# A change to a kernel

A Trainium2 kernel in raw Bass. Each change is traced through the code before it is run; then its result is given, and at the end why.

## The inputs

From the reference program:

~~~python
D_MODEL = 1024
BATCH = 1
SEQ = 256
DEPTH = 1
ATTN_HEADS = 8
ATTN_KV_HEADS = 2
ATTN_GROUP = ATTN_HEADS // ATTN_KV_HEADS
ATTN_HEAD_DIM = 64
ATTN_WIDTH = ATTN_HEADS * ATTN_HEAD_DIM
KV_WIDTH = ATTN_KV_HEADS * ATTN_HEAD_DIM
WINDOW = 128
ATTN_BLOCK = 128
HGRN_HEADS = 4
HGRN_DK = 128
HGRN_DV = 128
HGRN_WIDTH = HGRN_HEADS * HGRN_DK
HGRN_V_WIDTH = HGRN_HEADS * HGRN_DV
HGRN_CHUNK = 32
N_BRANCHES = 2
IN_WIDTH = ATTN_WIDTH + 2 * KV_WIDTH + 2 * HGRN_WIDTH + 2 * HGRN_V_WIDTH + N_BRANCHES * D_MODEL
PEER_HEADS = 8
PEER_N_KEYS = 128
PEER_N_EXPERTS = PEER_N_KEYS * PEER_N_KEYS
PEER_KEY_DIM = 128
PEER_TOPK = 16
PEER_TOKEN_BLOCK = 128
EPS = 1e-6
MASK_VALUE = -1e30
N_MEM = 256
D_MIX = D_MODEL
D_A = D_MIX // 4
D_B = D_MIX // 4
D_C = D_MIX // 2
H_A = 4
H_B = 4
H_C = 4
DH_A = D_A // H_A
DH_B = D_B // H_B
DH_C = D_C // H_C
CHUNK = 128
CONV_B = 31
CONV_C = 4
CONV_F = 3
N_XHEADS = 4
DH_X = D_MODEL // N_XHEADS
D_FF = ((8 * D_MODEL // 3 + 255) // 256) * 256
def setup_inputs(seed=0):
    out = dict(first_inputs(seed))
    for name, value in second_inputs(seed + 1).items():
        if name != "x":
            out[name + "_2"] = value
    return out
def setup_inputs(seed=0):
    import zlib
    import numpy as np
    out = dict(_drawn_inputs(seed))
    spreads = {}
    factors = {'hgrn_lb_logits': 3.351,
     'norm_mix_g_2': 2.989,
     'b_igate_2': 64.0,
     'ln_a_g_2': 8.0,
     'ln_a_b_2': 8.0,
     'conv_b_b_2': 4.061,
     'gn_b_g_2': 8.0,
     'gn_b_b_2': 8.0,
     'conv_c_b_2': 3.574,
     'hn_c_g_2': 7.824,
     'skip_c_2': 8.0,
     'norm_x_g_2': 8.0,
     'norm_mem_g_2': 8.0,
     'norm_ffn_g_2': 11.962,
     'conv_f_b_2': 17.227,
     'final_g_2': 7.844}
    for name, (base, spread) in spreads.items():
        noise = np.random.default_rng([zlib.crc32(name.encode()), seed]).standard_normal(out[name].shape)
        drawn = base * np.exp(spread * noise) if base else spread * noise
        out[name] = __import__('jax').numpy.asarray(drawn.astype(out[name].dtype))
    for name, factor in factors.items():
        out[name] = (out[name] * factor).astype(out[name].dtype)
    return out
~~~

## The kernel

This version passes the check below. Parts that the changes do not touch are left out, as marked.

~~~python
from contextlib import ExitStack
import numpy as np
import concourse.bass as bass
from concourse import mybir
ALU = mybir.AluOpType
ACT = mybir.ActivationFunctionType
F32 = mybir.dt.float32
F32R = mybir.dt.float32r
BF16 = mybir.dt.bfloat16
F16 = mybir.dt.float16
U32 = mybir.dt.uint32
I32 = mybir.dt.int32
AX = mybir.AxisListType.X
P = 128
D = 1024
T = 256
TB = 2
KD = D // P
DFF = 2816
EPS = 1e-6
# ... lines 21 to 23 left out
NRAW = 4
# ... lines 25 to 63 left out
def offsets(table):
    at, out = 0, {}
# ... lines 66 to 69 left out
KOFF, NKEEP = offsets(KEEP)
# ... lines 71 to 73 left out
BASE, NU = {}, 0
for _name, _k in STREAMS:
    BASE[_name] = NU
    NU += _k
def pair_table():
# ... lines 79 to 85 left out
    last, freed, first, n = [], [], {}, {"ev_act": 0, "ev_dve": 0}
    for name, a, b, size, by in stages:
        first[name] = len(last)
# ... lines 89 to 93 left out
PAIR_LAST, PAIR_FREED, PAIR = pair_table()
# ... lines 95 to 101 left out
def low_table():
    out, n = [], {"lo_dve": 0, "lo_pool": 0}
    for i in range(NU):
        by = "lo_pool" if on_pool(i) else "lo_dve"
        n[by] += 1
        out.append((by, n[by]))
    return out
LOW = low_table()
# ... lines 110 to 120 stand in the diff
hd_pe hd_act hd_dve hd_pool mask xv_ev cr_pe cr_act cr_dve
ff_a ff_c ff_g ff_h ff_lo
own_act own_dve own_pool zeros
""".split()
# ... lines 125 to 130 left out
class Side:
    def __init__(self):
        self.lists, self.marks = [[], [], [], []], set()
    def step(self, n=1):
        for _ in range(n):
            for z in self.lists:
                went = False
                while z and not went:
                    try:
                        next(z[0])
                        went = True
                    except StopIteration:
                        z.pop(0)
# ... lines 144 to 149 left out
def build(nc, x, mem, wdram, keep_d, con0_d, con1_d, con2_d, keys_d, w2c_d, gf_d, gf2_d, out):
    ctx = ExitStack()
    with ctx:
        def sb(name, n, dt=F32, c=ctx):
            return c.enter_context(nc.sbuf_tensor(name, [P, n], dt))
        def sem(name):
            return ctx.enter_context(nc.semaphore(name))
        banks = [ctx.enter_context(nc.psum_tensor(f"bank{i}", [P, 512], F32)) for i in range(8)]
# ... lines 158 to 161 left out
        xres = sb("xres", 2048)
        hTh = sb("hTh", 2048, F32R)
        hTl = sb("hTl", 2048, F32R)
        small = sb("small", 256)
# ... lines 166 to 198 left out
        def t3(ap, a):
            return ap.rearrange("p (a b) -> p a b", a=a)
        def t4(ap, a, b):
            return ap.rearrange("p (a b c) -> p a b c", a=a, b=b)
        def two(ap, n):
            return [t3(a, n) for a in ap]
# ... lines 205 to 214 left out
        K_ = pick(keep, 0, KOFF)
        ident = K_("ident")
        hTv = (t3(hTh[:, :], KD), t3(hTl[:, :], KD))
# ... lines 218 to 224 left out
        scr = a1(5632, 2048)
# ... lines 226 to 241 left out
        mrg = two(sub(R1, 2048, 4096), 8)
# ... lines 243 to 293 left out
        kT2 = t3(memx, 8)
# ... lines 295 to 333 left out
        oT2 = yT
        sx = small[:, 200:248]
        xs = A4[:, 2048:4096]
# ... lines 337 to 339 left out
        aF = two((R4[0][:, :], R4[1][:, :]), 22)
# ... lines 341 to 344 left out
        def pe_program(e):
            free = [None] * 8
            side, mid = Side(), Side()
            pair = [0]
            def use(b):
                if free[b]:
                    e.wait_ge(*free[b])
                free[b] = None
            def mm(o, l, r, st=True, sp_=True):
                return e.matmul(o, l, r, start=st, stop=sp_, skip_group_check=True)
            def three(o, a, b, start, stop):
                mm(o, a[0], b[0], start, False)
                mm(o, a[0], b[1], False, False)
                return mm(o, a[1], b[0], False, stop)
            def tr(o, i):
                k = i.shape[0]
                return e.transpose(o, i, ident[0:k, 0:k])
            def unit(i):
                by, n = LOW[i]
                e.wait_ge(s[by], n)
                return W(i)
            def spin(n, bk):
                use(bk)
                for _ in range(n):
                    mm(banks[bk][:, :], zero_b[:, :], zero_b[:, :].unsqueeze(1).to_broadcast([P, 4, P]))
            def norm_pe(j, src, bks=(0, 1, 2, 3), spins=(0, 0)):
                for b in range(TB):
                    if spins[b]:
                        spin(spins[b], 7)
# ... lines 374 to 393 stand in the diff
                    i = u0 + u
                    wv = [z.rearrange("p (n k c) -> p n k c", n=per, k=K) for z in unit(i)]
                    for j in range(per):
                        n = u * per + j
                        q = pair[0]
                        bk = 4 + q % 3
                        if n % 2 == 0:
                            use(bk)
                        for k in range(K):
                            if n == 0 and first:
                                first(k)
                            ins = three(banks[bk][:, (n % 2) * 256:(n % 2 + 1) * 256], [z[:, j, k, :] for z in wv],
                                        [z[:, k, :] for z in src], k == 0, k == K - 1)
                            if 2 * (j * K + k + 1) == KD:
                                mid.step()
                        if n % 2:
                            by, n_ev = PAIR_FREED[q]
                            free[bk] = (s[by], n_ev)
                            pair[0] += 1
                    ins.then_inc(s["w"], 1)
# ... lines 414 to 420 stand in the diff
                        k = u * per + kk
                        for h in range(nh) if half is None else (half,):
                            if k == 0:
                                use(bks[b * nh + h])
                            ins = three(banks[bks[b * nh + h]][:, :], [z[:, k, b * P:(b + 1) * P] for z in src],
                                        [z[:, kk, h * 512:(h + 1) * 512] for z in wv], k == 0, k == K - 1)
                    return ins
                units = K // per
                for u in range(units - 2 if pair else units):
                    ready(u * per)
                    wv = [t3(z, per) for z in unit(u0 + u)]
                    block(u, 0, wv)
                    block(u, 1, wv).then_inc(s["w"], 1)
                    side.step()
                if not pair:
                    return
                ready((units - 2) * per)
                ready((units - 1) * per)
                wa = [t3(z, per) for z in unit(u0 + units - 2)]
                wb = [t3(z, per) for z in unit(u0 + units - 1)]
                block(units - 2, 0, wa)
                block(units - 1, 0, wb).then_inc(s["acc0"], 1)
# ... lines 443 to 450 stand in the diff
                side.step()
            def attention(blk):
                nk, Sv, Ev, Bv, pTv = att_views(blk)
                a0, d0 = (0, 4)[blk], (0, 8)[blk]
                e.wait_ge(s["ev_act"], 3)
# ... lines 456 to 498 left out
            def hgrn_inner(z):
                e.wait_ge(s["hg_dve"], 12)
                bk = (7, 3)[z]
# ... lines 502 to 576 left out
            def gates(half):
                o1 = t4(oh1[:, :], OP, P)
                o2 = og[:, :].rearrange("p (m j i r) -> p m j i r", m=OP, j=2, r=2)
                for g in range(T // OB):
                    G = 32 * half + g
                    bk = gate_bank(half, g)
# ... lines 583 to 737 left out
            def cross():
                for h2 in range(2):
                    while pair[0] - PAIR["w_xq"] < 2 * (h2 + 1):
                        yield
                    for b in range(TB):
                        e.wait_ge(s["ev_act"], PAIR_FREED[PAIR["w_xq"] + 2 * h2 + 1][1])
# ... lines 744 to 772 left out
                        free[i] = (s["cr_dve"], 6 * h2 + 5 + i)
                        side.marks.add(f"o{h}")
                    yield
# ... lines 776 to 783 stand in the diff
            wv = [t3(z, KD) for z in unit(i)]
            for k in range(KD):
                ins = three(banks[6][:, 0:256], [z[:, k, :] for z in wv], [z[:, k, :] for z in hTv], k == 0, k == KD - 1)
            ins.then_inc(s["w"], 1)
            wv = [t3(z, KD) for z in unit(i + 1)]
# ... lines 789 to 799 left out
            lin_A(BASE["w_in_hi"], hTv, KD, 512, (5, 6), lambda k: None, False)
            free[5], free[6] = (s["hi_ev"], 1), (s["hi_ev"], 2)
            lin_T(BASE["w_in_g"], 16, hTv, KD)
            e.wait_ge(s["at_dve"], 16)
            lin_T(BASE["w_ap"], 4, yaT, 4)
# ... lines 805 to 815 stand in the diff
                for g in range(4):
                    use(g)
                    for q in range(4):
# ... lines 819 to 829 left out
            for n in range(128):
# ... lines 831 to 835 left out
                wv = [unit(BASE["v"] + m) for m in both]
# ... lines 837 to 849 left out
                else:
                    ins.then_inc(s["acc0"], 1)
# ... lines 852 to 873 left out
            for i in range(2):
                wv = [t3(z, 4) for z in unit(BASE["w2_v"] + i)]
# ... lines 876 to 882 left out
            by, n_ev = PAIR_FREED[pair[0]]
# ... lines 884 to 888 left out
            for i in range(2):
                bks = ((4, 5), (6, 7))[i]
# ... lines 891 to 905 left out
            lin_T(BASE["w_xk2"], 2, mT, KD)
            side.drain()
            side.lists[0].append(cross())
            lin_T(BASE["w_xq"], 8, hTv, KD, normed(4))
            def head_ready(k):
# ... lines 911 to 922 stand in the diff
            own = Own(s["own_act"])
            def act(o, i, func, **kw):
                return e.activation(o, i, func, **kw)
            def hi(i):
                if i >= NU:
                    return
                e.wait_ge(s_raw[i % NRAW], 16 * (i // NRAW + 1))
                if i >= NSPL:
                    e.wait_ge(s["w"], i - NSPL + 1)
                act(W(i)[0], raw[i % NRAW][:, :], ACT.Copy).then_inc(s["hi"], 1)
            def squares(src, scratch, b, h):
                o = b * D + h * 512
                act(scratch[:, o:o + 512], src[:, o:o + 512], ACT.Square, scale=float(D ** -0.5),
                    accum_out=small[:, 4 * b + h:4 * b + h + 1]).then_inc(s["n_sq"], 1)
            def residual_squares(r, scratch, blocks=range(TB)):
                for b in blocks:
# ... lines 939 to 944 stand in the diff
                    k = 2 * k2 + kk
                    act(dst[0][:, k, :], banks[bks[k2]][:, kk * 256:(kk + 1) * 256], ACT.Copy,
                        scale=K_(gname, k, k + 1)).then_inc(s["n_hi"], 1)
            def lin_T(u0, units, evict, after=None, per=1, steps=(1,)):
                for u in range(units):
                    i = u0 + u
                    hi(i + 2)
                    if (u + 1) * per % 2 == 0:
                        q = pair[0]
                        e.wait_ge(s["w"], i + 1)
                        evict((u + 1) * per - 2, t3(banks[4 + q % 3][:, :], 2))
                        pair[0] += 1
                    if after:
                        after(u)
                    side.step(steps[(i + 1) % len(steps)])
            def lin_A(u0, units, per=1, ready=None, hold=False, pair=True):
                for u in range(units):
                    if ready:
                        ready(u * per)
                    if not (hold and u == units - 1):
                        hi(u0 + u + 2)
                    if not pair or u != units - 2:
                        side.step()
# ... lines 968 to 1140 left out
            def mixer_c():
# ... lines 1142 to 1151 left out
                for q, dst in enumerate([qTm, kTm]):
                    for j in range(2):
                        e.wait_ge(s["mc_pe"], 2 * q + j + 1)
                        act(dst[:, 2 * j:2 * j + 2, :], t3(banks[2 * q + j][:, :], 2), ACT.Copy,
                            scale=float(np.float32(P ** -0.5)) if q == 0 else 1.0).then_inc(s["mc_act"], 1)
# ... lines 1157 to 1194 left out
                for j in range(2):
                    e.wait_ge(s["hd_dve"], 13 + j)
                    act(yT[0][:, 4 + 2 * j:6 + 2 * j, :], xcT[:, 2 * j:2 * j + 2, :], ACT.Copy).then_inc(s["hd_act"], 1)
# ... lines 1198 to 1200 left out
            def cross():
                for h2 in range(2):
                    while pair[0] - PAIR["w_xq"] < 2 * (h2 + 1):
                        yield
                    for b in range(TB):
# ... lines 1206 to 1208 left out
                        for q in range(2):
                            ins = act(p2[:, g, q, :], t3(banks[b][:, :], 2)[:, q, :], ACT.Exp, bias=nm[:, q:q + 1],
                                      scale=1.0 / 16.0, accum_out=sm_[:, q:q + 1])
# ... lines 1212 to 1218 left out
                    for i in range(2):
                        h = 2 * h2 + i
                        e.wait_ge(s["cr_pe"], 6 * h2 + 5 + i)
                        act(oT2[0][:, 2 * h:2 * h + 2, :], t3(banks[i][:, :], 2), ACT.Copy).then_inc(s["cr_act"], 1)
                        side.marks.add(f"o{h}")
                    yield
            def copy_to(dst, n0=0):
                return lambda n, pb: act(dst[:, n0 + n:n0 + n + 2, :], pb, ACT.Copy).then_inc(s["ev_act"], 1)
            for b, landed in enumerate([s_in, s_in2]):
                e.wait_ge(landed, 16)
                for h in range(2):
# ... lines 1230 to 1239 stand in the diff
            hi(BASE["w_in_t"] + 6)
            hi(BASE["w_in_t"] + 7)
            e.wait_ge(s["w"], BASE["w_in_t"] + 6)
            act(aqT[:, 4, :], banks[6][:, 0:256], ACT.Copy)
            act(av, banks[6][:, 256:512], ACT.Copy).then_inc(s["ev_act"], 1)
            pair[0] += 1
            def take_in(n, pb):
                dst, func = [(q_s, ACT.Silu), (f_s, ACT.Sigmoid), (hg_s, ACT.Copy)][n // 4]
                act(t3(dst, 4)[:, n % 4:n % 4 + 2, :], pb, func).then_inc(s["ev_act"], 1)
# ... lines 1249 to 1253 left out
            for b in range(TB):
                e.wait_ge(s["w"], BASE["w_in_hi"] + 4)
                act(hi_s[:, b * 512:(b + 1) * 512], banks[5 + b][:, :], ACT.Copy).then_inc(s["hi_ev"], 1)
            def take_gate(n, pb):
                act(ga[:, n:n + 2, :] if n < 8 else gh[:, n - 8:n - 6, :], pb, ACT.Copy).then_inc(s["ev_act"], 1)
# ... lines 1259 to 1263 left out
            def merge_hi(n, pb=None):
                if n:
                    e.wait_ge(s["mg_sum"], n // 2)
                    act(mrg[0][:, n - 2:n, :], ga[:, n - 2:n, :], ACT.Copy).then_inc(s["mg_hi"], 1)
            lin_T(BASE["w_ap"], 4, after_dve, per=2)
            side.drain()
# ... lines 1270 to 1279 stand in the diff
                    e.wait_ge(s["sc_pe"], 4 * b + g + 1)
                    act(sc_store[b][:, g * 512:(g + 1) * 512], banks[g][:, :], ACT.Copy).then_inc(s["sc_act"], 1)
            def gelu(n0):
                def f(n, pb):
                    if 256 * (n0 + n + 2) > 15872:
                        e.wait_ge(s["rt_dve"], 8)
                    act(acts[:, n0 + n:n0 + n + 2, :], pb, ACT.Gelu).then_inc(s["ev_act"], 1)
# ... lines 1287 to 1295 left out
            for n in range(128):
# ... lines 1297 to 1300 left out
                if n == 126:
                    continue
                side.step()
# ... lines 1304 to 1311 stand in the diff
            def take2(n0):
                def f(n, pb):
                    n += n0
                    dst, func = ((aT, ACT.Copy) if n < 2 else (gT, ACT.Sigmoid) if n < 4 else
                                 (xcT[:, n - 4:n - 2, :], ACT.Copy) if n < 8 else
                                 (ocT[:, n - 8:n - 6, :], ACT.Sigmoid) if n < 12 else (uT, ACT.Gelu))
                    act(dst, pb, func).then_inc(s["ev_act"], 1)
# ... lines 1319 to 1329 left out
            act(vg, banks[4 + pair[0] % 3][:, :], ACT.Gelu).then_inc(s["ev_act"], 1)
# ... lines 1331 to 1344 left out
            def norm_x():
                for k2 in range(4):
                    norm_hi(4, "g_x2", hTv, k2)
                yield
            side.lists[0].append(norm_x())
            lin_T(BASE["w_xk2"], 2, copy_to(kT2, 6))
            side.drain()
# ... lines 1352 to 1361 stand in the diff
                if j >= 4:
                    e.wait_ge(s["ff_lo"], j - 3)
                act(gF[:, z:z + T], pb[:, 0, :], ACT.Copy).then_inc(s["ff_a"], 1)
            def ffn_rest(u):
                if u % 2 == 0 and 2 <= u < 46:
# ... lines 1367 to 1369 left out
                    act(gF[:, z:z + T], cF[:, z:z + T], ACT.Gelu, bias=K_("cfb", j, j + 1)).then_inc(s["ff_g"], 1)
                elif u % 2 and 3 <= u < 47:
                    j = (u - 3) // 2
                    z = (j % 4) * T
                    e.wait_ge(s["ev_dve"], 8 + j + 1)
                    act(aF[0][:, j, :], cF[:, z:z + T], ACT.Copy).then_inc(s["ff_h"], 1)
            lin_T(BASE["w_up"], 44, ffn_copy, ffn_rest)
# ... lines 1377 to 1383 stand in the diff
            own = Own(s["own_dve"])
            def again():
                e.wait_ge(own.sem, own.n)
            def ts(o, i, s1, s2, op0, op1=ALU.bypass):
                if s2 is None:
                    return e.tensor_scalar(o, i, s1, None, op0)
# ... lines 1390 to 1397 stand in the diff
                    h, l = W(i)
                    tt(l, raw[i % NRAW][:, :], h.bitcast(F32), ALU.subtract).then_inc(s["lo_dve"], 1)
            def rms_sum(r, b):
                st = small[:, 4 * b:4 * b + 4]
                e.wait_ge(s["n_sq"], 4 * r + 2 * b + 2)
                ts(st[:, 3:4], st[:, 0:1], st[:, 1:2], EPS, ALU.add, ALU.add).then_inc(s["n_sum"], 1)
            def scaled(r, src, dst, b, part=range(4)):
                e.wait_ge(s["n_rstd"], 2 * r + b + 1)
                for c in part:
                    o = b * D + c * 256
                    ts(dst[:, o:o + 256], src[:, o:o + 256], small[:, 4 * b + 2:4 * b + 3], None, ALU.mult
                       ).then_inc(s["n_scaled"], 1)
# ... lines 1410 to 1412 left out
            def norm_lo(j, gname, dst, k2, bks=(0, 1, 2, 3)):
                e.wait_ge(s["n_hi"], 8 * j + 2 * k2 + 2)
                for kk in range(2):
                    k = 2 * k2 + kk
                    stt(dst[1][:, k, :], banks[bks[k2]][:, kk * 256:(kk + 1) * 256], K_(gname, k, k + 1),
                        dst[0][:, k, :].bitcast(F32), ALU.mult, ALU.subtract).then_inc(s["n_lo"], 1)
            def add(stage, b0, last, b, h):
                e.wait_ge(*((s["acc0"], ACC0[stage]), (s["acc1"], ACC1[stage]), (s["w"], last))[b * (h + 1)])
                o = b * D + h * 512
                tt(xres[:, o:o + 512], banks[b0 + 2 * b + h][:, :], xres[:, o:o + 512], ALU.add).then_inc(s["r_add"], 1)
            def add_and_sum(stage, b0, last, r):
                add(stage, b0, last, 0, 0)
                add(stage, b0, last, 0, 1)
# ... lines 1426 to 1431 stand in the diff
                rms_sum(r, 1)
                scaled(r, xres, dst, 1)
            def final_scale(r, g, b):
                e.wait_ge(s["n_rstd"], 2 * r + b + 1)
                for h in range(2):
                    z = xres[:, b * D + h * 512:b * D + (h + 1) * 512]
                    stt(z, z, small[:, 4 * b + 2:4 * b + 3], g[:, h * 512:(h + 1) * 512], ALU.mult, ALU.mult
                        ).then_inc(s["final"], 1)
            def lin_T(u0, units, evict=None, before=None, per=1, steps=(1,)):
                for u in range(units):
                    i = u0 + u
                    lo(i + 2)
                    if before:
                        before(u)
                    if (u + 1) * per % 2 == 0:
                        q = pair[0]
                        if evict:
                            e.wait_ge(s["w"], i + 1)
                            evict((u + 1) * per - 2, t3(banks[4 + q % 3][:, :], 2))
                        pair[0] += 1
                    side.step(steps[(i + 1) % len(steps)])
            def lin_A(u0, units, per=1, ready=None, hold=False, pair=True):
                for u in range(units):
                    if ready:
                        ready(u * per)
                    if not (hold and u == units - 1):
                        lo(u0 + u + 2)
                    if not pair or u != units - 2:
                        side.step()
# ... lines 1461 to 1683 left out
            def gates(half):
# ... lines 1685 to 1705 left out
                def weigh(g):
                    G, t = 32 * half + g, g * OB
                    e.wait_ge(s["ev_act"], PAIR_FREED[PAIR["u"] + 31 + 32 * half][1])
# ... lines 1709 to 1719 left out
            def cut_acts(n):
# ... lines 1721 to 1723 left out
                tt(cut(1, n), acts[:, n, :], cut(0, n).bitcast(F32), ALU.subtract).then_inc(s["ca_lo"], 1)
# ... lines 1725 to 1737 left out
            def bridge():
                add_and_sum("v", 0, BASE["v"] + 128, 3)
                yield
                rms_sum(3, 1)
                e.wait_ge(s_gf, 16)
                final_scale(3, gfin, 0)
# ... lines 1744 to 1751 stand in the diff
                yield
                for k2 in range(4):
                    norm_lo(3, "g_mix2", hTv, k2)
            def gate_rows():
# ... lines 1756 to 1758 left out
                ts(t0, banks[0][32:36, 0:256], C2("bf")[0:4, :], None, ALU.add).then_inc(s["gr_dve"], 1)
# ... lines 1760 to 1763 left out
                tt(t1, lf, t1, ALU.subtract).then_inc(s["gr_dve"], 1)
# ... lines 1765 to 1787 left out
                ts(t0[:, P:T], pm[:, P:T], -1.0, mm_[:, P - 1:P], ALU.mult, ALU.add).then_inc(s["gr_dve"], 1)
# ... lines 1789 to 1875 left out
            def mixer_c():
# ... lines 1877 to 1957 left out
                for j in range(2):
                    e.wait_ge(s["hd_act"], 19 + j)
                    y = [a[:, 4 + 2 * j:6 + 2 * j, :] for a in yT]
                    tt(y[1], xcT[:, 2 * j:2 * j + 2, :], y[0].bitcast(F32), ALU.subtract).then_inc(s["hd_dve"], 1)
                side.marks.update(("y_c0", "y_c1"))
                yield
            def cross():
                for h2 in range(2):
                    while pair[0] - PAIR["w_xq"] < 2 * (h2 + 1):
                        yield
                    for b in range(TB):
# ... lines 1969 to 1973 left out
                        ts(nm, mx, -1.0 / 16.0, None, ALU.mult).then_inc(s["cr_dve"], 1)
# ... lines 1975 to 1981 left out
                    for i in range(2):
# ... lines 1983 to 1985 left out
                        tt(y[1], t3(banks[i][:, :], 2), y[0].bitcast(F32), ALU.subtract).then_inc(s["cr_dve"], 1)
# ... lines 1987 to 1989 left out
            rms_sum(0, 0)
            scaled(0, xres, scr, 0, (0, 1))
            e.wait_ge(s_in2, 16)
            rms_sum(0, 1)
            scaled(0, xres, scr, 0, (2, 3))
# ... lines 1995 to 2002 stand in the diff
            again()
            own(tt(lbs[:, 4:8], l0, lbs[:, 0:4], ALU.subtract))
            tt(lbs[:, 8:12], l1, lbs[:, 0:4], ALU.subtract).then_inc(s["lb_dve"], 1)
# ... lines 2006 to 2024 left out
            def merge_a(n, pb):
                e.wait_ge(s["sig"], 3 + n // 2)
                tt(ga[:, n:n + 2, :], ga[:, n:n + 2, :], pb, ALU.mult).then_inc(s["ev_dve"], 1)
            def merge_h(n, pb):
                e.wait_ge(s["sig"], 7 + n // 2)
                tt(gh[:, n:n + 2, :], gh[:, n:n + 2, :], pb, ALU.mult).then_inc(s["ev_dve"], 1)
                e.wait_ge(s["ev_dve"], 4 + n // 2 + 1)
                tt(ga[:, n:n + 2, :], ga[:, n:n + 2, :], gh[:, n:n + 2, :], ALU.add).then_inc(s["mg_sum"], 1)
                merge_lo(n)
            def merge_lo(n):
                if n:
                    e.wait_ge(s["mg_hi"], n // 2)
                    tt(mrg[1][:, n - 2:n, :], ga[:, n - 2:n, :], mrg[0][:, n - 2:n, :].bitcast(F32), ALU.subtract
                       ).then_inc(s["mg_lo"], 1)
            lin_T(BASE["w_ap"], 4, merge_a, per=2)
            side.drain()
# ... lines 2041 to 2049 stand in the diff
            own(e.tensor_copy(t3(iota_b[:, :], P), K_("iota").unsqueeze(2).to_broadcast([P, P, 2])))
            side.lists[0] += [routing(0), routing(1)]
            lin_T(BASE["u"], 62, steps=U1_STEPS)
            side.drain()
# ... lines 2054 to 2073 left out
            tt(wgp[1][:, :], C2("wgate"), wgp[0][:, :].bitcast(F32), ALU.subtract).then_inc(s["wg_lo"], 1)
# ... lines 2075 to 2096 left out
            def norm_x():
                for k2 in range(4):
                    norm_lo(4, "g_x2", hTv, k2)
                yield
            side.lists[0].append(norm_x())
            lin_T(BASE["w_xk2"], 2)
            side.drain()
# ... lines 2104 to 2112 stand in the diff
                e.wait_ge(s["ff_a"], j + 1)
                if j >= 4:
                    e.wait_ge(s["ff_lo"], j - 3)
                conv(cF[:, z:z + T], gF[:, z:z + T], lambda i: K_("cfw", 3 * j + i, 3 * j + i + 1), 3
                     ).then_inc(s["ff_c"], 1)
            def ffn_rest(u):
                if u % 2 == 0 and 4 <= u < 48:
# ... lines 2120 to 2122 left out
                    tt(aF[1][:, j, :], cF[:, z:z + T], aF[0][:, j, :].bitcast(F32), ALU.subtract
                       ).then_inc(s["ff_lo"], 1)
                elif u % 2 and 3 <= u < 47:
# ... lines 2126 to 2128 left out
                    q = PAIR["w_up"] + j
                    tt(cF[:, z:z + T], gF[:, z:z + T], t3(banks[4 + q % 3][:, :], 2)[:, 1, :], ALU.mult
                       ).then_inc(s["ev_dve"], 1)
            lin_T(BASE["w_up"], 44, ffn_conv, ffn_rest)
# ... lines 2133 to 2142 stand in the diff
            own = Own(s["own_pool"])
            def lo(i):
                if i < NU and LOW[i][0] == "lo_pool":
                    e.wait_ge(s["hi"], i + 1)
                    h, l = W(i)
                    e.tensor_tensor(l, raw[i % NRAW][:, :], h.bitcast(F32), ALU.subtract).then_inc(s["lo_pool"], 1)
            def rstd(r):
                for b in range(TB):
                    st = small[:, 4 * b:4 * b + 4]
                    e.wait_ge(s["n_sum"], 2 * r + b + 1)
                    e.tensor_tensor(st[:, 2:3], st[:, 3:4], mhalf, ALU.pow).then_inc(s["n_rstd"], 1)
            def units(u0, n, steps=(1,)):
# ... lines 2155 to 2176 left out
            e.wait_ge(s["n_scaled"], 8)
# ... lines 2178 to 2181 left out
                e.tensor_scalar(bias8[:, h * 256:(h + 1) * 256], C0("dist"), -slope, None, ALU.mult
                                ).then_inc(s["at_bias"], 1)
            e.wait_ge(s["at_bias"], 8)
            for h in range(8):
# ... lines 2186 to 2192 stand in the diff
                lo(BASE["v"] + n + 2)
                if n == 126:
                    continue
                side.step()
# ... lines 2197 to 2207 left out
            side.lists[0].append(mixer_a())
            units(BASE["w2_t"] + 14, 2)
            side.lists[0].append(mixer_c())
            units(BASE["w_xv"], BASE["w_xk2"] - BASE["w_xv"])
# ... lines 2212 to 2218 stand in the diff
        def sp_program(e):
            def fetch(i):
                if i >= NRAW:
                    by, n = LOW[i - NRAW]
                    e.wait_ge(s[by], n)
# ... lines 2224 to 2229 left out
            at = [0]
            e.dma_start(xres[:, 0:D], x[0:P, :]).then_inc(s_in, 16)
            e.dma_start(xres[:, D:2 * D], x[P:2 * P, :]).then_inc(s_in2, 16)
# ... lines 2233 to 2237 left out
            e.wait_ge(s["w"], BASE["w_pq"])
# ... lines 2239 to 2242 left out
            for b in range(TB):
                e.dma_start(memx[:, b * D:(b + 1) * D], mem[b * P:(b + 1) * P, :]).then_inc(s_mem, 16)
            fetch_to(BASE["v"] + 72)
            e.dma_start(A3[:, NCON2:NCON2 + D], gf_d.partition_broadcast(P)).then_inc(s_gf, 16)
            fetch_to(BASE["v"] + 78)
            e.dma_start(A3[:, NCON2 + D:NCON2 + D + 1536], w2c_d).then_inc(s_w2c, 16)
# ... lines 2249 to 2251 left out
            e.wait_ge(s["r_add"], 16)
# ... lines 2253 to 2260 left out
        block = ctx.enter_context(nc.Block())
# ... lines 2262 to 2297 left out
def tiles_T(w):
    K, N = w.shape[0] // P, w.shape[1] // P
# ... lines 2300 to 2302 left out
def tiles_A(w):
    K, N = w.shape[0] // P, w.shape[1]
# ... lines 2305 to 2319 left out
    s["w_in_t"] = tiles_T(np.concatenate([w[:, heads], w[:, 512:1792], w[:, 2304:2816]], 1))
# ... lines 2321 to 2324 left out
    s["w_out"] = tiles_A(a["w_out"][0])
    s["w_pq"] = tiles_T(a["w_peer_q"][0])
# ... lines 2327 to 2335 left out
    s["w_xk"] = tiles_T(a["w_xkv_2"][0][:, 0:768])
# ... lines 2337 to 2339 left out
    s["w_xo"] = tiles_A(a["w_xo_2"][0])
    up = tiles_T(a["w_up_2"][0])
    s["w_up"] = np.ascontiguousarray(up.reshape(2, 22, P, UNIT).transpose(1, 0, 2, 3).reshape(44, P, UNIT))
    s["w_down"] = tiles_A(a["w_down_2"][0])
# ... lines 2344 to 2388 left out
~~~

## The check

Each version is built for the chip and then run in the instruction-level simulator with its race detector on. The run must end, and the outputs must be finite and agree with the reference within bounds. A version can fail by a data race, a semaphore race, a deadlock, NaN or inf, wrong values, a read of memory that it has not written, or a refusal by the build. The simulator fills memory that was never written with NaN and refuses most reads of bytes that still belong to an earlier tile.

## Change 1, to the kernel above

~~~diff
--- before.py
+++ after.py
@@ -110,11 +110,14 @@
 UNITS = [(name, i) for name, k in STREAMS for i in range(k)]
 ACC0 = {name: i + 1 for i, name in enumerate(("w_out", "v", "w2_out", "w_xo", "w_down"))}
 ACC1 = {name: i + 1 for i, name in enumerate(("w_out", "v", "w2_out", "w_xo", "w_down"))}
+ACC2 = {name: i + 1 for i, name in enumerate(("w_out", "w_xo", "w_down"))}
+SCALED = (0, 8, 12, 20, 28, 36)
+SCALED0 = {1: 0, 5: 4}
 B_TAPS = (2, 0, 0, 3, 6, 7, 7, 6)
 U1_STEPS = (1,) * 13 + (2,)
 SEMS = """
-hi lo_dve lo_pool w acc0 acc1 ev_act ev_dve
-n_sq n_sum n_rstd n_scaled n_tr n_hi n_lo r_add final half
+hi lo_dve lo_pool w acc0 acc1 acc2 ev_act ev_dve
+n_sq n_sum n_rstd n_scaled n_scaled0 n_tr n_hi n_lo r_add r_part final half
 sig lb_dve lb_act at_bias at_pe at_act at_dve hi_ev hg_pe hg_act hg_dve mg_sum mg_hi mg_lo
 sc_pe sc_act rt_pe rt_act rt_dve g_og g_pe g_mul ca_hi ca_lo
 wsT wg_hi wg_lo gr_pe gr_act gr_dve ma_pe ma_act ma_dve ma_pool mb_pe mb_act mb_dve mc_pe mc_act mc_dve
@@ -374,20 +377,51 @@
                     for k2 in range(4):
                         if b == 0:
                             use(bks[k2])
-                        e.wait_ge(s["n_scaled"], 8 * j + 4 * b + k2 + 1)
+                        e.wait_ge(s["n_scaled"], SCALED[j] + 4 * b + k2 + 1)
                         for kk in range(2):
                             ins = tr(banks[bks[k2]][:, (kk * 2 + b) * P:(kk * 2 + b + 1) * P],
                                      src[:, b * D + (2 * k2 + kk) * P:b * D + (2 * k2 + kk + 1) * P])
                         ins.then_inc(s["n_tr"], 1)
                 for k2 in range(4):
                     free[bks[k2]] = (s["n_lo"], 8 * j + 2 * k2 + 2)
-            def normed(j, spins=0):
-                def first(k):
-                    if k == 0 and spins:
-                        spin(spins, 7)
-                    if k % 2 == 0:
-                        e.wait_ge(s["n_lo"], 8 * j + 2 * (k // 2) + 2)
-                return first
+            def norm_tiles(j, src, spins):
+                for b in range(TB):
+                    if spins[b]:
+                        spin(spins[b], 7)
+                    for k in range(KD):
+                        if b == 0 and k < 4:
+                            use(k)
+                        if k % 2 == 0:
+                            if b == 0 and j in SCALED0:
+                                e.wait_ge(s["n_scaled0"], SCALED0[j] + k // 2 + 1)
+                            else:
+                                e.wait_ge(s["n_scaled"], SCALED[j] + (4 * b if j not in SCALED0 else 0) + k // 2 + 1)
+                        if b and k >= 4:
+                            e.wait_ge(s["n_lo"], 8 * j + k - 4 + 1)
+                        o = (k // 4 * 2 + b) * P
+                        ins = tr(banks[k % 4][:, o:o + P], src[:, b * D + k * P:b * D + (k + 1) * P])
+                        if b:
+                            ins.then_inc(s["n_tr"], 1)
+                for k in range(4):
+                    free[k] = (s["n_lo"], 8 * j + 4 + k + 1)
+            def lin_T_head(u0, j, spins):
+                bk = 4 + pair[0] % 3
+                use(bk)
+                wa, wb = (two(unit(u0 + i), KD) for i in range(2))
+                spin(spins, 7)
+                for k in range(KD):
+                    e.wait_ge(s["n_lo"], 8 * j + k + 1)
+                    h = [z[:, k, :] for z in hTv]
+                    ins = three(banks[bk][:, 0:256], [z[:, k, :] for z in wa], h, k == 0, k == KD - 1)
+                    if k == KD - 1:
+                        ins.then_inc(s["w"], 1)
+                    ins = three(banks[bk][:, 256:512], [z[:, k, :] for z in wb], h, False, k == KD - 1)
+                ins.then_inc(s["w"], 1)
+                by, n_ev = PAIR_FREED[pair[0]]
+                free[bk] = (s[by], n_ev)
+                pair[0] += 1
+            def normed(j):
+                return lambda k: e.wait_ge(s["n_lo"], 8 * j + 2 * (k // 2) + 2) if k % 2 == 0 else None
             def lin_T(u0, units, src, K, first=None, after=None, steps=(1,)):
                 per = KD // K
                 for u in range(units):
@@ -414,7 +448,7 @@
                     if after:
                         after(u)
                     side.step(steps[(i + 1) % len(steps)])
-            def lin_A(u0, src, K, N, bks, ready, pair=True):
+            def lin_A(u0, src, K, N, bks, ready, pair=True, split=False):
                 per, nh = UNIT // N, N // 512
                 def block(u, b, wv, half=None):
                     for kk in range(per):
@@ -443,8 +477,19 @@
                 if nh == 2:
                     block(units - 2, 1, wa, 0)
                     block(units - 1, 1, wb, 0).then_inc(s["acc1"], 1)
-                    block(units - 2, 1, wa, 1).then_inc(s["w"], 1)
-                    block(units - 1, 1, wb, 1).then_inc(s["w"], 1)
+                    if split:
+                        for c in range(2):
+                            o = banks[bks[3]][:, 256 * c:256 * c + 256]
+                            for k, wv in ((K - 2, wa), (K - 1, wb)):
+                                ins = three(o, [z[:, k, P:2 * P] for z in src],
+                                            [z[:, 0, 512 + 256 * c:768 + 256 * c] for z in wv], False, k == K - 1)
+                                if c:
+                                    ins.then_inc(s["w"], 1)
+                            if not c:
+                                ins.then_inc(s["acc2"], 1)
+                    else:
+                        block(units - 2, 1, wa, 1).then_inc(s["w"], 1)
+                        block(units - 1, 1, wb, 1).then_inc(s["w"], 1)
                 else:
                     block(units - 2, 1, wa).then_inc(s["w"], 1)
                     block(units - 1, 1, wb).then_inc(s["w"], 1)
@@ -776,8 +821,9 @@
             e.wait_ge(s["zeros"], 1)
             spin(15, 7)
             e.wait_ge(s_keep, 16)
-            norm_pe(0, scr, spins=(0, 1))
-            lin_T(BASE["w_in_t"], 4, hTv, KD, normed(0, 2))
+            norm_tiles(0, scr, (0, 1))
+            lin_T_head(BASE["w_in_t"], 0, 2)
+            lin_T(BASE["w_in_t"] + 2, 2, hTv, KD)
             e.wait_ge(s_con1, 16)
             i = BASE["w_in_t"] + 4
             use(6)
@@ -805,11 +851,13 @@
             side.drain()
             e.wait_ge(s["hg_dve"], 25)
             lin_T(BASE["w_hp"], 4, yhT, 4)
-            lin_A(BASE["w_out"], mrg, KD, D, (0, 1, 2, 3), lambda k: e.wait_ge(s["mg_lo"], k // 2 + 1))
+            lin_A(BASE["w_out"], mrg, KD, D, (0, 1, 2, 3), lambda k: e.wait_ge(s["mg_lo"], k // 2 + 1),
+                  split=True)
             for i in range(4):
                 free[i] = (s["r_add"], i + 1)
-            norm_pe(1, scr, spins=(4, 2))
-            lin_T(BASE["w_pq"], 16, hTv, KD, normed(1, 4))
+            norm_tiles(1, scr, (4, 1))
+            lin_T_head(BASE["w_pq"], 1, 2)
+            lin_T(BASE["w_pq"] + 2, 14, hTv, KD)
             e.wait_ge(s["ev_act"], PAIR_FREED[PAIR["w_pq"] + 7][1])
             e.wait_ge(s_keys, 16)
             for b in range(TB):
@@ -911,12 +959,13 @@
                 h = k // 2
                 side.until(f"o{h}")
                 e.wait_ge(s["cr_dve"], 6 * (h // 2) + 5 + h % 2)
-            lin_A(BASE["w_xo"], oT2, KD, D, (4, 5, 6, 7), head_ready)
+            lin_A(BASE["w_xo"], oT2, KD, D, (4, 5, 6, 7), head_ready, split=True)
             for i in range(4):
                 free[4 + i] = (s["r_add"], 12 + i + 1)
-            norm_pe(5, xs, spins=(4, 2))
-            lin_T(BASE["w_up"], 44, hTv, KD, normed(5, 4))
-            lin_A(BASE["w_down"], aF, 22, D, (0, 1, 2, 3), lambda k: e.wait_ge(s["ff_lo"], k + 1))
+            norm_tiles(5, xs, (4, 1))
+            lin_T_head(BASE["w_up"], 5, 2)
+            lin_T(BASE["w_up"] + 2, 42, hTv, KD)
+            lin_A(BASE["w_down"], aF, 22, D, (0, 1, 2, 3), lambda k: e.wait_ge(s["ff_lo"], k + 1), split=True)
         def act_program(e):
             side = Side()
             pair = [0]
@@ -939,6 +988,26 @@
                     for h in range(2):
                         e.wait_ge(s["r_add"], 4 * r + 2 * b + h + 1)
                         squares(xres, scratch, b, h)
+            def part_squares(r, scratch):
+                for b, h, n in ((0, 0, 512), (0, 1, 512), (1, 0, 512), (1, 1, 256)):
+                    if n == 512:
+                        e.wait_ge(s["r_add"], 4 * r + 2 * b + h + 1)
+                    else:
+                        e.wait_ge(s["r_part"], {0: 1, 3: 2, 4: 3}[r])
+                    o = b * D + h * 512
+                    act(scratch[:, o:o + n], xres[:, o:o + n], ACT.Square, scale=float(D ** -0.5),
+                        accum_out=small[:, 4 * b + h:4 * b + h + 1]).then_inc(s["n_sq"], 1)
+            def scaled0(r, dst):
+                e.wait_ge(s["n_rstd"], 2 * r + 1)
+                for c in range(4):
+                    act(dst[:, c * 256:c * 256 + 256], xres[:, c * 256:c * 256 + 256], ACT.Copy, scale=small[:, 2:3]
+                        ).then_inc(s["n_scaled0"], 1)
+            def norm_hi_tiles(j, gname):
+                for k in range(KD):
+                    e.wait_ge(s["n_tr"], 8 * j + k + 1)
+                    o = k // 4 * 256
+                    act(hTv[0][:, k, :], banks[k % 4][:, o:o + 256], ACT.Copy, scale=K_(gname, k, k + 1)
+                        ).then_inc(s["n_hi"], 1)
             def norm_hi(j, gname, dst, k2, bks=(0, 1, 2, 3)):
                 e.wait_ge(s["n_tr"], 8 * j + 4 + k2 + 1)
                 for kk in range(2):
@@ -1230,10 +1299,8 @@
                     squares(xres, scr, b, h)
             e.wait_ge(s_keep, 16)
             hi(0)
-            norm_hi(0, "g_mix", hTv, 0)
             hi(1)
-            for k2 in range(1, 4):
-                norm_hi(0, "g_mix", hTv, k2)
+            norm_hi_tiles(0, "g_mix")
             e.wait_ge(s["lb_dve"], 1)
             act(lbs[:, 12:20], lbs[:, 4:12], ACT.Exp).then_inc(s["lb_act"], 1)
             lin_T(BASE["w_in_t"], 4, copy_to(aqT))
@@ -1270,10 +1337,10 @@
             lin_T(BASE["w_hp"], 4, merge_hi, per=2)
             merge_hi(8)
             lin_A(BASE["w_out"], 8, hold=True)
-            residual_squares(0, scr)
+            part_squares(0, scr)
+            scaled0(1, scr)
             hi(BASE["w_pq"] + 1)
-            for k2 in range(4):
-                norm_hi(1, "g_ffn", hTv, k2)
+            norm_hi_tiles(1, "g_ffn")
             lin_T(BASE["w_pq"], 16, copy_to(qT))
             for b in range(TB):
                 for g in range(4):
@@ -1304,8 +1371,15 @@
                 if n == 72:
                     side.lists[0].append(mem_norm())
             side.lists[0].append(bridge())
+            hi(BASE["w_xk"] + 2)
             side.step()
-            lin_T(BASE["w_xk"], 6, copy_to(kT2))
+            side.step()
+            hi(BASE["w_xk"] + 3)
+            e.wait_ge(s["w"], BASE["w_xk"] + 2)
+            copy_to(kT2)(0, t3(banks[4 + pair[0] % 3][:, :], 2))
+            pair[0] += 1
+            side.step()
+            lin_T(BASE["w_xk"] + 2, 4, copy_to(kT2, 2))
             e.wait_ge(s_con2, 16)
             side.drain()
             act(wgp[0][:, :], C2("wgate"), ACT.Copy).then_inc(s["wg_hi"], 1)
@@ -1352,10 +1426,10 @@
             side.lists[0].append(cross())
             lin_T(BASE["w_xq"], 8, copy_to(qT2))
             lin_A(BASE["w_xo"], 8, 1, lambda k: side.until(f"o{k // 2}"), hold=True)
-            residual_squares(3, xs)
+            part_squares(3, xs)
+            scaled0(6, xs)
             hi(BASE["w_up"] + 1)
-            for k2 in range(4):
-                norm_hi(5, "g_ffn2", hTv, k2)
+            norm_hi_tiles(5, "g_ffn2")
             def ffn_copy(n, pb):
                 j = n // 2
                 z = (j % 4) * T
@@ -1377,7 +1451,7 @@
             for u in range(22):
                 hi(BASE["w_down"] + u + 2)
                 ffn_rest(44 + u)
-            residual_squares(4, xs)
+            part_squares(4, xs)
         def dve_program(e):
             side = Side()
             pair = [0]
@@ -1390,8 +1464,8 @@
                 return e.tensor_scalar(o, i, s1, s2, op0, op1)
             def tt(o, a, b, op):
                 return e.tensor_tensor(o, a, b, op)
-            def stt(o, a, z, b, op0, op1):
-                return e.scalar_tensor_tensor(o, a, z, b, op0, op1)
+            def stt(o, a, z, b, op0, op1, **kw):
+                return e.scalar_tensor_tensor(o, a, z, b, op0, op1, **kw)
             def lo(i):
                 if i < NU and LOW[i][0] == "lo_dve":
                     e.wait_ge(s["hi"], i + 1)
@@ -1426,6 +1500,33 @@
                 add(stage, b0, last, 1, 0)
                 rms_sum(r, 0)
                 add(stage, b0, last, 1, 1)
+            def part_add_and_sum(stage, b0, last, r, scratch):
+                add(stage, b0, last, 0, 0)
+                add(stage, b0, last, 0, 1)
+                add(stage, b0, last, 1, 0)
+                rms_sum(r, 0)
+                for c in range(2):
+                    e.wait_ge(*((s["acc2"], ACC2[stage]), (s["w"], last))[c])
+                    z = xres[:, D + 512 + 256 * c:D + 768 + 256 * c]
+                    ins = tt(z, banks[b0 + 3][:, 256 * c:256 * c + 256], z, ALU.add)
+                    ins.then_inc(s[("r_part", "r_add")[c]], 1)
+                e.wait_ge(s["r_add"], 4 * {1: 0, 6: 3, 7: 4}[r] + 4)
+                own(stt(scratch[:, D + 768:2 * D], z, 1.0 / D, z, ALU.mult, ALU.mult, accum_out=small[:, 8:9]))
+                again()
+                st = small[:, 4:8]
+                e.wait_ge(s["n_sq"], 4 * r + 4)
+                own(ts(small[:, 9:10], st[:, 0:1], st[:, 1:2], EPS, ALU.add, ALU.add))
+                again()
+                tt(st[:, 3:4], small[:, 8:9], small[:, 9:10], ALU.add).then_inc(s["n_sum"], 1)
+            def part_norm(stage, b0, last, r, dst):
+                part_add_and_sum(stage, b0, last, r, dst)
+                scaled(r, xres, dst, 1)
+            def norm_lo_tiles(j, gname):
+                for k in range(KD):
+                    e.wait_ge(s["n_hi"], 8 * j + k + 1)
+                    o = k // 4 * 256
+                    stt(hTv[1][:, k, :], banks[k % 4][:, o:o + 256], K_(gname, k, k + 1), hTv[0][:, k, :].bitcast(F32),
+                        ALU.mult, ALU.subtract).then_inc(s["n_lo"], 1)
             def residual_norm(stage, b0, last, r, dst):
                 add_and_sum(stage, b0, last, r)
                 scaled(r, xres, dst, 0)
@@ -1744,8 +1845,8 @@
                 yield
                 final_scale(3, gfin, 1)
                 rms_sum(4, 0)
+                rms_sum(4, 1)
                 scaled(4, xres, scr3, 0)
-                rms_sum(4, 1)
                 yield
                 scaled(4, xres, scr3, 1)
                 yield
@@ -1995,8 +2096,7 @@
             scaled(0, xres, scr, 1)
             lo(0)
             e.wait_ge(s_keep, 16)
-            for k2 in range(4):
-                norm_lo(0, "g_mix", hTv, k2)
+            norm_lo_tiles(0, "g_mix")
             l0, l1 = C1("lb", 0, 4), C1("lb", 4, 8)
             e.wait_ge(s_con1, 16)
             own(tt(lbs[:, 0:4], l0, l1, ALU.max))
@@ -2041,9 +2141,8 @@
             lin_T(BASE["w_hp"], 4, merge_h, per=2)
             merge_lo(8)
             lin_A(BASE["w_out"], 8, hold=True)
-            residual_norm("w_out", 0, BASE["w_out"] + 8, 1, scr)
-            for k2 in range(4):
-                norm_lo(1, "g_ffn", hTv, k2)
+            part_norm("w_out", 0, BASE["w_out"] + 8, 1, scr)
+            norm_lo_tiles(1, "g_ffn")
             lin_T(BASE["w_pq"], 16)
             e.wait_ge(s["w"], BASE["w_pq"] + 1)
             own(e.tensor_copy(banks[7][:, 0:16], K_("iota16")))
@@ -2104,9 +2203,8 @@
             side.lists[0].append(cross())
             lin_T(BASE["w_xq"], 8)
             lin_A(BASE["w_xo"], 8, 1, lambda k: side.until(f"o{k // 2}"), hold=True)
-            residual_norm("w_xo", 4, BASE["w_xo"] + 8, 6, xs)
-            for k2 in range(4):
-                norm_lo(5, "g_ffn2", hTv, k2)
+            part_norm("w_xo", 4, BASE["w_xo"] + 8, 6, xs)
+            norm_lo_tiles(5, "g_ffn2")
             def ffn_conv(n, pb):
                 j = n // 2
                 z = (j % 4) * T
@@ -2133,10 +2231,9 @@
             for u in range(22):
                 lo(BASE["w_down"] + u + 2)
                 ffn_rest(44 + u)
-            add_and_sum("w_down", 0, NU, 7)
+            part_add_and_sum("w_down", 0, NU, 7, xs)
             e.wait_ge(s_gf2, 16)
             final_scale(7, gfin2, 0)
-            rms_sum(7, 1)
             final_scale(7, gfin2, 1)
         def pool_program(e):
             side = Side()
@@ -2186,7 +2283,7 @@
                 e.tensor_tensor(bias8[:, h * 256:(h + 1) * 256], bias8[:, h * 256:(h + 1) * 256], C0("wmask"), ALU.add
                                 ).then_inc(s["at_bias"], 1)
             rstd(1)
-            e.wait_ge(s["n_scaled"], 16)
+            e.wait_ge(s["n_scaled"], 12)
             lo(BASE["w_pq"] + 1)
             units(BASE["u"], 128)
             for n in range(128):
@@ -2212,7 +2309,7 @@
             side.drain()
             rstd(5)
             rstd(6)
-            e.wait_ge(s["n_scaled"], 48)
+            e.wait_ge(s["n_scaled"], 40)
             lo(BASE["w_up"] + 1)
             units(BASE["w_up"], 66)
             rstd(7)
~~~

### Trace

1. The hunks in order.
 - Tables: ACC2, SCALED=(0,8,12,20,28,36), SCALED0={1:0,5:4}; new semaphores acc2, n_scaled0, r_part.
 - PE: `norm_pe` waits through SCALED; new `norm_tiles` and `lin_T_head`; `lin_A` gains `split`; norms 0, 1, 5 and w_out, w_xo, w_down move to the new forms.
 - ACT: `part_squares`, `scaled0`, `norm_hi_tiles`; the w_xk opening is unrolled by hand.
 - DVE: `part_add_and_sum`, `part_norm`, `norm_lo_tiles`; `rms_sum(4, 1)` moves up; the last `rms_sum(7, 1)` goes.
 - Pool: `n_scaled` waits 16→12 and 48→40.

2. `n_scaled` counts. Norm 0 gives 4+4 = 8 in total. Norm 1 now gives DVE `scaled(r, xres, dst, 1)` = 4, ending at 12. Norms 2, 3, 4 give 8 each: 20, 28, 36. Norm 5 gives 4, ending at 40. SCALED[j] is the start of each, so all six agree. Pool's 12 and 40 follow.
 `scaled0` adds 4 per norm: 0 for j=1, 4 for j=5. These agree.

3. `n_tr`, `n_hi`, `n_lo` counts. Old: 8 `n_tr` per norm (b times k2), 8 `n_hi`, 8 `n_lo`. In `norm_tiles` only b=1 increments, for k=0..7, giving 8. `norm_hi_tiles` and `norm_lo_tiles` each give 8. Later bases of 8*j stay right.

4. Can `norm_tiles` deadlock? At b=0 all eight transposes go out: tile k to bank k%4, columns (k//4*2)*128. At b=1, k=0..3 write columns 128..255 and increment `n_tr` to 8j+1..4. For k=4 the wait is `n_lo` >= 8j+1: DVE has read bank 0's columns 0..255. ACT has read them before, since `norm_lo_tiles` waits on `n_hi`. Then k=4 writes bank 0 columns 384..511. Tile 4's b=0 half, columns 256..383, was written earlier, before any reader began.
 Is there a bank conflict? Bank k is read by ACT and DVE only after `n_tr` 8j+k+1. PE's next access to it is tile k+4, which waits for `n_lo`. ACT reads tile 4 after `n_tr` 8j+5, which follows DVE's tile 0 read. ACT on tile k+1 touches another bank while DVE reads tile k. At the end, `free[k] = (s["n_lo"], 8 * j + 4 + k + 1)` covers tile k+4.
 A transpose with start clears has_written bits, not data, and it overwrites; nothing accumulates here.

5. Readiness in norm 0. For j=0, not in SCALED0, the waits run 0+4b+k//2+1: 1..4, then 5..8. In j=1, b=0 uses `n_scaled0`; b=1 uses SCALED[1]+k//2+1 = 9..12. `part_norm` scales 256 columns at a time, two tiles per count, which fits.
 `spin` uses bank 7 through `use(7)`, as before; the 4 and 1 spins sit before each b. For norm 5, bank 7 is free at (r_add, 16). Spins run before b=0's transposes, and `use(7)` waits for r_add 16. DVE reaches r_add 16 in `part_add_and_sum` without needing the norm. No cycle.

6. `lin_T_head`. Two units are needed at once: `unit(u0)` and `unit(u0+1)`, before any `w` increment. Splitting of unit i+1 by ACT must not wait on `w` from u0. `hi(i)` waits `w >= i - NSPL + 1`; the NSPL value is left out, but ACT has `hi(0)`, `hi(1)` before `norm_hi_tiles` and `hi(BASE["w_pq"] + 1)` in the same place. For w_pq, hold=True leaves out `hi(u0 + u + 2)` at the last unit, so w_pq+0 is split by u=6 and +1 explicitly later. `hi(w_pq+1)` stands after `scaled0` and before `norm_hi_tiles`. It waits for `w` of a w_out unit, incremented by the w_out tail without needing the norm. DVE's lo for w_pq+1 lies on Pool, by `lo(BASE["w_pq"] + 1)` after its wait at 12, or on DVE if LOW says so; DVE has no explicit lo(+1) here. The passing code had the same split, and unit 1 was needed there too, so on_pool must hold it. For unit 1 in norm 0, DVE does `lo(0)` only; Pool's part is left out.
 Does PE now need unit 1 before something that depends on PE? Pool's lo for w_pq+1 follows `n_scaled` >= 12 from DVE, which PE's `lin_T_head` does not gate. For norm 0, Pool's left-out lines after `n_scaled` 8 cover it; DVE and Pool are not gated by PE's `lin_T_head` there, as far as printed.

7. Does ACT's lin_T wait for something that breaks? ACT's `lin_T(BASE["w_in_t"], 4, ...)`: u=0 does `hi(i+2)`, needing `w >= i+2-NSPL+1`. With both `w` increments coming at the end of the head, hi(2) may wait for `w` >= 1 at NSPL=2, which arrives. `norm_hi_tiles` precedes it and feeds the head's `n_lo` waits. No cycle.
 In the head, wa's group opens with start at k=0, which clears the whole bank's bits. wb uses start False: bits of columns 256..511 are clear, so its first product overwrites and sets; later ones add. At k=0, `three` for wa has only its first matmul start, and that precedes wb. `w` increments land on wa's last and wb's last, two units, as needed. The units' `per` is 1 at K=KD, so two units fill one pair.
 The head drops `side.step` and `mid.step` calls on PE for units 0 and 1. At w_pq and w_in_t side lists may hold generators? Side is stepped rather than fixed in time, and `drain`/`until` complete them; w_pq follows `side.drain()` with no printed append. w_up follows drained cross via `until`; any remnant of cross is emptied by o3's mark, with `yield` left, harmless.

8. `lin_A` split. The fourth block half, bank bks[3], 256 columns each. Units before units-2 have opened that bank with start at k=0, so start False accumulates. For K=KD, N=1024, `per` = UNIT//N = 1, so `z[:, 0, 512+256c:...]` is right with wa being K-2 and wb K-1. For w_down K=22, units=22 likewise.
 c=0: `acc2` on the last. c=1: both matmul triples increment `w`, giving two `w`. Total w stays 8 per w_out. wa is still read during c=1's first triple, whose increment says unit 6 done; c=0 has read both before.
 PE writes columns 256..511 of bank bks[3] in c=1 while DVE, after acc2, reads columns 0..255 of that same bank. Is this a PSUM bank conflict?

9. Testing it. DVE: `e.wait_ge(*((s["acc2"], ACC2[stage]), (s["w"], last))[c])` and for c=0 `tt(z, banks[b0 + 3][:, 0:256], z, ALU.add)`. It is released by acc2, the c=0 completion. PE follows at once with c=1 into the same bank, partitions 0..127, six matmuls with no wait on `r_part`. The Trainium skill (PSUM page) says TensorE write with VectorE read on one bank × quadrant at once is a PSUM_COLLISION, disjoint columns included, and that the chip does not arbitrate. All four quadrants overlap.
 Does any line order them? PE waits on nothing between c=0 and c=1; `unit` was consumed before. Six matmuls of 256 columns are issued back to back, so DVE's 256-column PSUM read starts while they run. Nothing closes it.

10. Remaining places.
 - n_sq: part_squares gives four per stage; 4r+4 needed with r=1: ACT's fourth is at 8. Agrees.
 - `part_squares(3, xs)` r_part 2; DVE's order of r_part is w_out 1, w_xo 2, w_down 3. Agrees.
 - r_add: three plus one per stage. Agrees.
 - Scratch: DVE writes scratch D+768..2D, ACT writes D+512..D+768; disjoint. small[:, 8:10] was not seen in use elsewhere in printed lines.
 - n_sum for (r, 1) follows `rms_sum(r, 0)` on DVE: two per norm.
 - `scaled0` overwrites scr row 0 after ACT's own squares there; the n_rstd wait reaches through n_sq, so it is ordered.
 - `rms_sum(4, 1)` moved earlier waits only n_sq 20 from ACT; whether ACT's bridge depends on the earlier `scaled` is left out.

11. Weighing: the counts and accumulation flags hold. The one unclosed place is DVE reading half of bank b0+3 while PE writes the other half, on every one of the three split stages. It is met first at w_out, and is certain in timing if the race detector treats a bank as the unit of conflict. The forecast is a race report naming a PSUM bank.

Verdict before the run: it fails with a data race (chance of passing: 20 in 100).

### Result

The version failed with a data race.

~~~text
PsumBankConflict: PSUM bank conflict (core 0): DVE READ(bank3) and the earlier PE WRITE(bank3) both use PSUM bank 3, partitions 0-31, and nothing orders them: the earlier instruction is PE instruction #1362 and engine DVE is only synchronized with PE instructions through #1356.
Prior Instruction I-2513 :  PE Matmult out=[dt.float32@bank3_set+256:[[512, 128], [1, 256]]] in=[dt.float32r@whi2_set+768:[[1024, 128], [1, 256]], dt.float32r@R1l_set+3968:[[4096, 128], [1, 128]]] start_tensor_calc=False stop_tensor_calc=True tile_size=(128, 128) tile_position=(0, 0)  update:S[s_w]++1
Current Instruction I-12545 : DVE TensorTensor wait:S[s_acc2]>=1 out=[dt.float32@xres_set+1536:[[2048, 128], [1, 256]]] in=[dt.float32@bank3_set:[[512, 128], [1, 256]], dt.float32@xres_set+1536:[[2048, 128], [1, 256]]] op=AluOpType.add  update:S[s_r_part]++1
~~~

## Trying a fix

Step 9 found it: PE #1362 is the `c=1` matmul at `bank3_set+256`, while the DVE read at `bank3_set` waits only for `s_acc2`, hence #1356. PE must wait for that read's `r_part` before `c=1`, in all three split stages.

~~~diff
--- before.py
+++ after.py
@@ -480,4 +480,6 @@
                     if split:
                         for c in range(2):
+                            if c:
+                                e.wait_ge(s["r_part"], split)
                             o = banks[bks[3]][:, 256 * c:256 * c + 256]
                             for k, wv in ((K - 2, wa), (K - 1, wb)):
@@ -853,5 +855,5 @@
             lin_T(BASE["w_hp"], 4, yhT, 4)
             lin_A(BASE["w_out"], mrg, KD, D, (0, 1, 2, 3), lambda k: e.wait_ge(s["mg_lo"], k // 2 + 1),
-                  split=True)
+                  split=1)
             for i in range(4):
                 free[i] = (s["r_add"], i + 1)
@@ -960,5 +962,5 @@
                 side.until(f"o{h}")
                 e.wait_ge(s["cr_dve"], 6 * (h // 2) + 5 + h % 2)
-            lin_A(BASE["w_xo"], oT2, KD, D, (4, 5, 6, 7), head_ready, split=True)
+            lin_A(BASE["w_xo"], oT2, KD, D, (4, 5, 6, 7), head_ready, split=2)
             for i in range(4):
                 free[4 + i] = (s["r_add"], 12 + i + 1)
@@ -966,5 +968,5 @@
             lin_T_head(BASE["w_up"], 5, 2)
             lin_T(BASE["w_up"] + 2, 42, hTv, KD)
-            lin_A(BASE["w_down"], aF, 22, D, (0, 1, 2, 3), lambda k: e.wait_ge(s["ff_lo"], k + 1), split=True)
+            lin_A(BASE["w_down"], aF, 22, D, (0, 1, 2, 3), lambda k: e.wait_ge(s["ff_lo"], k + 1), split=3)
         def act_program(e):
             side = Side()
~~~

Counts 1, 2 and 3 match the order of DVE's `r_part` increments, so each `c=1` write follows the read. The main risk is a cycle: DVE must split the unit after the stage first. `whi2` in the message points to at least three split slots, so that split likely needs only `w` of units before the last two. Hidden faults in the new norm, in `small[:, 8:10]` or in the moved `rms_sum(4, 1)` remain possible. Chance of passing: 77 in 100.

The patched version passed the check.

The run confirms the ordering in the check; the patched version was not run on a chip. The wait cures the fault at all three split stages. It gives up PE's `c=1` matmuls running beside DVE's `c=0` add, and holds them behind DVE's earlier adds and `rms_sum(r, 0)`. The forecast's "DVE must split the unit after the stage first" rests on the left-out `on_pool`, and its "likely needs only `w` of units before the last two" on the left-out `NSPL`; `w_down` has no unit after it.

## Why change 1 failed

The rule that decides is on the Trainium skill's PSUM page: a TensorE write and a VectorE read of one bank × quadrant collide even on disjoint columns, so `acc2` on the last `c=0` matmul frees columns but not the bank. Before the change DVE waited for `(s["w"], last)` before it touched that bank. A chip would be harmed too if the accesses overlap in time (not run): error 1004 and, mostly, wrong read data.

The trace in hindsight. Steps 8 and 9 decided it: step 8 set PE's columns 256 to 511 against DVE's read of the same bank, and step 9 found no wait between c=0 and c=1. Step 11's condition, "if the race detector treats a bank as the unit of conflict", is settled by the message. Step 9's "DVE's 256-column PSUM read starts while they run" and step 11's "certain in timing" went too far: DVE first does its earlier adds and `rms_sum(r, 0)`, and the message shows a missing order, not an overlap in time. The counts of steps 2 and 3, and the tile norms and `lin_T_head` of steps 4 to 7, stand unchanged in the patched version, so the simulator does not object to them. Step 6 rested on the left-out `on_pool` and `NSPL`, and step 10 left ACT's bridge open. The runs showed no second fault.

To carry over. When a matmul output is split so that another engine can start on the first part early, check which PSUM bank the remaining matmuls write: disjoint columns of one bank in the same 32-partition quadrant still need a wait, or another bank.
